# A change to a kernel

A Trainium2 kernel in raw Bass. Each change is traced through the code before it is run; then its result is given, and at the end why.

## The inputs

From the reference program:

~~~python
D_MODEL = 1024
BATCH = 1
SEQ = 1024
DEPTH = 1
GRID_W = 64
CTX_LEN = 256
FOURIER_GROUPS = 4
FOURIER_GROUP_DIM = 128
FOURIER_WIDTH = FOURIER_GROUPS * FOURIER_GROUP_DIM
LRU_WIDTH = D_MODEL
LRU_HEADS = 8
LRU_HEAD_DIM = LRU_WIDTH // LRU_HEADS
CONV_WIDTH = 4
CONV_PAD_LEFT = 1
LRU_C = 8.0
IN_WIDTH = FOURIER_WIDTH + 2 * LRU_WIDTH + 2 * D_MODEL
PEER_HEADS = 8
PEER_KEY_DIM = 256
PEER_HALF_DIM = PEER_KEY_DIM // 2
N_KEYS = 128
N_EXPERTS = N_KEYS * N_KEYS
PEER_TOPK = 16
TOKEN_BLOCK = 128
NORM_EPS = 1e-6
POS_BASE = 10000.0
kernel_name = "hybrid_fourier_rglru_peer_dit_block"
_drawn_inputs = setup_inputs
def setup_inputs(seed: int = 0) -> dict:
    key = jax.random.key(seed)
    ks = jax.random.split(key, 26)
    D, F, R, L = D_MODEL, FOURIER_WIDTH, LRU_WIDTH, DEPTH
    nrm = lambda k, shape, s: jax.random.normal(k, shape, jnp.float32) * s
    a0 = jax.random.uniform(ks[16], (L, 2, R), jnp.float32, 0.9, 0.999)
    return {
        'x': nrm(ks[0], (BATCH, SEQ, D), 1.0),
        'c': nrm(ks[1], (BATCH, D), 1.0),
        'ctx': nrm(ks[2], (BATCH, CTX_LEN, D), 1.0),
        'c_ctx': nrm(ks[3], (D,), 1.0),
        'w_mod': nrm(ks[4], (L, D, 6 * D), D ** -0.5),
        'b_mod': nrm(ks[5], (L, 6 * D), 0.01),
        'norm1_g': 1.0 + nrm(ks[6], (L, D), 0.05),
        'norm2_g': 1.0 + nrm(ks[7], (L, D), 0.05),
        'w_in': nrm(ks[8], (L, D, IN_WIDTH), D ** -0.5),
        'w_fourier': nrm(ks[9], (L, F, D), F ** -0.5),
        'conv_w': nrm(ks[10], (L, CONV_WIDTH, R), CONV_WIDTH ** -0.5),
        'conv_b': nrm(ks[11], (L, R), 0.01),
        'lru_wa': nrm(ks[12], (L, 2, LRU_HEADS, LRU_HEAD_DIM, LRU_HEAD_DIM), LRU_HEAD_DIM ** -0.5),
        'lru_ba': nrm(ks[13], (L, 2, R), 0.01),
        'lru_wx': nrm(ks[14], (L, 2, LRU_HEADS, LRU_HEAD_DIM, LRU_HEAD_DIM), LRU_HEAD_DIM ** -0.5),
        'lru_bx': nrm(ks[15], (L, 2, R), 0.01),
        'lru_lambda': jnp.log(a0) - jnp.log1p(-a0),
        'w_lru_out': nrm(ks[17], (L, R, D), R ** -0.5),
        'w_out': nrm(ks[18], (L, D, D), D ** -0.5),
        'b_out': nrm(ks[19], (L, D), 0.01),
        'peer_wq': nrm(ks[20], (L, D, PEER_HEADS * PEER_KEY_DIM), D ** -0.5),
        'peer_keys': nrm(ks[21], (L, PEER_HEADS, 2, N_KEYS, PEER_HALF_DIM), PEER_HALF_DIM ** -0.5),
        'peer_u': nrm(ks[22], (L, N_EXPERTS, D), D ** -0.5),
        'peer_v': nrm(ks[23], (L, N_EXPERTS, D), 1.0),
        'final_g': 1.0 + nrm(ks[24], (D,), 0.05),
    }
def setup_inputs(seed=0):
    import zlib
    import numpy as np
    out = dict(_drawn_inputs(seed))
    spreads = {}
    factors = {'lru_ba': 6.913, 'lru_bx': 5.173, 'b_out': 3.459}
    for name, (base, spread) in spreads.items():
        noise = np.random.default_rng([zlib.crc32(name.encode()), seed]).standard_normal(out[name].shape)
        drawn = base * np.exp(spread * noise) if base else spread * noise
        out[name] = __import__('jax').numpy.asarray(drawn.astype(out[name].dtype))
    for name, factor in factors.items():
        out[name] = (out[name] * factor).astype(out[name].dtype)
    return out
~~~

## The kernel

This version passes the check below. Parts that the changes do not touch are left out, as marked.

~~~python
import concourse.bass as bass
from concourse import mybir
from contextlib import ExitStack
def build_block(nc, t_in, mod_dram, x1_dram, out):
    f32, bf16, u32 = mybir.dt.float32, mybir.dt.bfloat16, mybir.dt.uint32
    ALU, ACT, AXX = mybir.AluOpType, mybir.ActivationFunctionType, mybir.AxisListType.X
    ds = bass.ds
    P = 128
    T, D = out.shape
    TC = t_in["ctx"].shape[0]
    KD = D // P
    NT = T // P
    NTC = TC // P
    G = t_in["wf"].shape[2]
    R = t_in["lru_gates"].shape[0]
    TA = TC + T
    H = 512
    NH = T // H
    MC = t_in["w_mod"].shape[0]
    PH = t_in["keys"].shape[1] // 2
    NK = t_in["keys"].shape[2]
    TOPK = 16
    RING = 8
    BATCH = 4
    NB = TOPK // BATCH
    END_AT = 2
    AHEAD = 2
    NF = NT // 2
    ME = 4
    EPS = 1e-6
    LRU_C = 8.0
    NEG = -3.0e38
    WSLOT = 3584
    ZX0, ZY0, ZGA0, ZGB0 = G, G + R, G + 2 * R, G + 2 * R + KD
    ctx = ExitStack()
    with ctx:
        def sb(name, shape, dt=f32):
            return ctx.enter_context(nc.sbuf_tensor(name, shape, dt))
        def sem(name):
            return ctx.enter_context(nc.semaphore(name))
        xs = sb("xs", [P, NT, D])
        lru = sb("lru", [P, 9 * 1288])
        hT = sb("hT", [P, KD, TA])
        ybT = sb("ybT", [P, KD, T])
        yT = sb("yT", [P, G, T])
        wgt = sb("wgt", [P, 2 * WSLOT])
        consts = sb("consts", [P, P + TOPK + 1])
        ident, iota, ones = consts[:, 0:P], consts[:, P:P + TOPK], consts[:, P + TOPK:P + TOPK + 1]
        head_vecs = sb("head_vecs", [P, 12, R])
        c_cols = sb("c_cols", [P, KD, 2])
        c_silu = sb("c_silu", [P, KD, 2])
        mod_cols = sb("mod_cols", [P, 4, KD])
        gain1 = sb("gain1", [P, 2, KD])
        lam = sb("lam", [P, 8, 2 * R])
        ssq = sb("ssq", [P, NT + NTC])
        rstd = sb("rstd", [P, NT + NTC])
        zero = sb("zero", [P, P])
        small = sb("small", [P, 8])
        s_sb = sb("s_sb", [P, 2, NK])
        s_rep = sb("s_rep", [P, NK])
        cand = sb("cand", [P, TOPK, TOPK])
        cand_rep = sb("cand_rep", [P, TOPK, TOPK])
        q_sb = sb("q_sb", [P, 2 * P])
        qT_sb = sb("qT_sb", [P, 2, P])
        key_val = sb("key_val", [P, 2, TOPK])
        key_idx = sb("key_idx", [P, 2, TOPK], u32)
        key_idxf = sb("key_idxf", [P, 2, TOPK])
        top_val = sb("top_val", [P, TOPK])
        top_pos = sb("top_pos", [P, TOPK], u32)
        top_ab = sb("top_ab", [P, 2, TOPK], u32)
        top_abf = sb("top_abf", [P, 2, TOPK])
        picked = sb("picked", [P, 2, TOPK])
        top_exp = sb("top_exp", [P, TOPK])
        soft = sb("soft", [P, 4])
        dots = sb("dots", [P, TOPK])
        gact = sb("gact", [P, BATCH])
        wrow = sb("wrow", [P, BATCH])
        diag = sb("diag", [P, BATCH, P])
        idx_stage = sb("idx_stage", [P, TOPK], u32)
        sq_junk = sb("sq_junk", [P, D], bf16)
        pos_row = lru[:, 0:NT * H].rearrange("p (i n) -> p i n", i=NT)
        pos_col = lru[:, 4096:4608]
        dft_mid = lru[0:1, 5632:5632 + H + 1]
        dft_chan = lru[:, 5632 + T:5632 + T + 4 * P]
        dft_fwd, dft_rev = dft_chan[:, 0:2 * P], dft_chan[:, 2 * P:4 * P]
        mod_stage = lru[:, 8192:9216].rearrange("p (b n) -> p b n", b=2)
        mod_sum = lru[:, 9216:10240].rearrange("p (b n) -> p b n", b=2)
        w_mod_ring = ybT[:, :, :].rearrange("p a n -> p (a n)").rearrange("p (b k n) -> p b k n", b=2, k=KD)
        b_mod = [wgt[0:2, u * WSLOT + 3072:(u + 1) * WSLOT] for u in range(2)]
        xhat = yT[:, 0:2, :]
        ctx_raw = yT[:, 2:2 + NTC, :]
        zfT = yT[:, 0:2, :].rearrange("p a n -> p (a n)")[:, 0:T + 1]
        PQ = lru[:, 0:NF * G * 2 * P].rearrange("p (t g n) -> p t g n", t=NF, g=G)
        pq_mid = lru[0:1, 4096:4096 + G * P]
        def wview(u, at, k):
            return wgt[:, u * WSLOT + at:u * WSLOT + at + k * P].rearrange("p (k n) -> p k n", k=k)
        w_a = [wview(u, 0, KD) for u in range(2)]
        w_b = [wview(u, 1024, KD) for u in range(2)]
        w_g = [wview(u, 2048, 4) for u in range(2)]
        w_l = [wview(u, 2048, KD) for u in range(2)]
        w_f = [wview(u, 3072, G) for u in range(2)]
        dft_t = [wgt[:, u * WSLOT + 1024:u * WSLOT + 1024 + 2 * H + 1] for u in range(2)]
        def larr(i):
            return lru[:, i * 1288:i * 1288 + TA]
        zpad = lru[:, 8 * 1288:8 * 1288 + TA + 6]
        ZL = TC + 3
        xc, tmp = larr(0), larr(1)
        rg, ig, ag = [larr(2), larr(3)], [larr(4), larr(5)], [larr(6), larr(7)]
        merged = lru[:, 0:KD * T].rearrange("p (k n) -> p k n", k=KD)
        sig_a, sig_b = lru[:, 8192:9216], lru[:, 9216:10240]
        hT_flat = hT[:, :, :].rearrange("p a n -> p (a n)")
        ybT_flat = ybT[:, :, :].rearrange("p a n -> p (a n)")
        wq_k = [hT_flat[:, k * 2048:(k + 1) * 2048] for k in range(5)] + \
               [ybT_flat[:, k * 2048:(k + 1) * 2048] for k in range(3)]
        keys_T = ybT_flat[:, 6144:8192].rearrange("p (m n) -> p m n", m=2 * PH)
        ring = [lru[:, s * 2 * D:(s + 1) * 2 * D] for s in range(4)] + \
               [xs[:, 2 * s:2 * s + 2, :].rearrange("p a n -> p (a n)") for s in range(4)]
        dot_junk = lru[:, 8192:9216].bitcast(bf16).rearrange("p (b n) -> p b n", b=2)
        eidx = lru[:, 9216:10240].bitcast(u32)
        gates = lru[:, 10240:11264]
        gain2_row, shift2_row, gate2_row, final_row = (yT[:, j, :] for j in range(4))
        h2T = wgt[:, 0:1024].rearrange("p (k n) -> p k n", k=KD)
        h2_next, h2_cur, x1_front, x1_end, acc_sb, norm2_row = (wgt[:, j * D:(j + 1) * D] for j in range(1, 7))
        bank = [ctx.enter_context(nc.psum_tensor(f"bank{i}", [P, H], f32)) for i in range(8)]
        W_LATE = 7
        w_out_k = [wq_k[k][:, D:2 * D] for k in range(5)] + [gate2_row, final_row, h2_cur]
        merged_tile = [lru[:, 8192:8192 + D].rearrange("p (k n) -> p k n", k=KD),
                       wq_k[5][:, D:2 * D].rearrange("p (k n) -> p k n", k=KD)]
        bout_row, gate1_row, mix_tmp = wq_k[6][:, D:2 * D], x1_end, acc_sb
        setup_loaded = sem("setup_loaded")
        x_loaded = sem("x_loaded")
        silu_done = sem("silu_done")
        w_mod_loaded = [sem("w_mod_loaded0"), sem("w_mod_loaded1")]
        b_mod_loaded = [sem("b_mod_loaded0"), sem("b_mod_loaded1")]
        mod_matmul = sem("mod_matmul")
        mod_rows = sem("mod_rows")
        mod_stored = [sem("mod_stored0"), sem("mod_stored1")]
        mod_cols_loaded = sem("mod_cols_loaded")
        pos_added = sem("pos_added")
        pos_row_added = sem("pos_row_added")
        squares = sem("squares")
        means = sem("means")
        roots = sem("roots")
        lam_dve = sem("lam_dve")
        lam_act = sem("lam_act")
        xhat_ready = sem("xhat_ready")
        x_transposed = sem("x_transposed")
        h_act = sem("h_act")
        h_dve = sem("h_dve")
        w_loaded = [sem("w_loaded0"), sem("w_loaded1")]
        gate_w_loaded = [sem("gate_w_loaded0"), sem("gate_w_loaded1")]
        mod_summed = sem("mod_summed")
        mod_late = sem("mod_late")
        dft_loaded = [sem("dft_loaded0"), sem("dft_loaded1")]
        dft_used = sem("dft_used")
# ... lines 156 to 164 left out
        zy_done = sem("zy_done")
        zy_read = sem("zy_read")
        conv_started = sem("conv_started")
        conv_done = sem("conv_done")
        gate_done = sem("gate_done")
        gate_read = sem("gate_read")
        gx_done = sem("gx_done")
        decay_squared = sem("decay_squared")
        norm_ready = sem("norm_ready")
        norm_root = sem("norm_root")
        yb_ready = sem("yb_ready")
        ga_done, ya_done, gb_done, yb_done = sem("ga_done"), sem("ya_done"), sem("gb_done"), sem("yb_done")
        ga_read, gb_read = sem("ga_read"), sem("gb_read")
        ya_read, yb_read = sem("ya_read"), sem("yb_read")
        merge_done = sem("merge_done")
        w_out_loaded = sem("w_out_loaded")
        gate1_loaded = sem("gate1_loaded")
        bout_gated = sem("bout_gated")
        tile_staged = sem("tile_staged")
        bias_added = sem("bias_added")
        mix_done = sem("mix_done")
        x1_ready = sem("x1_ready")
        x1_stored = sem("x1_stored")
        wq_loaded = sem("wq_loaded")
        wq_late_loaded = sem("wq_late_loaded")
        rows_loaded = sem("rows_loaded")
        late_rows_loaded = sem("late_rows_loaded")
        x1_front_loaded = sem("x1_front_loaded")
        x1_carried = sem("x1_carried")
        sq2_done = sem("sq2_done")
        mean2_done = sem("mean2_done")
        root2_done = sem("root2_done")
        h2_ready = sem("h2_ready")
        h2_transposed = sem("h2_transposed")
        h2T_ready = sem("h2T_ready")
        q_done = sem("q_done")
        q_copied = sem("q_copied")
        qT_done = sem("qT_done")
        qT_copied = sem("qT_copied")
        score_done = sem("score_done")
        score_copied = sem("score_copied")
        max_ready = sem("max_ready")
        exp_done = sem("exp_done")
        picks_done = sem("picks_done")
        landed = [sem(f"landed{s}") for s in range(RING)]
        ring_free = sem("ring_free")
        idx_staged = sem("idx_staged")
        dots_done = sem("dots_done")
        diag_done = sem("diag_done")
        acc_done = sem("acc_done")
        acc_copied = sem("acc_copied")
        y_squared = sem("y_squared")
        mean3_done = sem("mean3_done")
        root3_done = sem("root3_done")
        out_ready = sem("out_ready")
        out_stored = sem("out_stored")
        SETUP = 5
        block = ctx.enter_context(nc.Block())
        @block.sync
        def _(sp):
            sp.dma_start(consts[:, :], t_in["consts"]).then_inc(setup_loaded, 16)
            sp.dma_start(c_cols[:, :, :], t_in["c_cols"]).then_inc(setup_loaded, 16)
            sp.dma_start(head_vecs[:, :, :], t_in["head_vecs"]).then_inc(setup_loaded, 16)
            sp.dma_start(dft_mid, t_in["dft_mid"]).then_inc(setup_loaded, 16)
            sp.dma_start(dft_chan, t_in["dft_chan"]).then_inc(setup_loaded, 16)
            def load_mod(c):
                sp.dma_start(w_mod_ring[:, c % 2], t_in["w_mod"][c]).then_inc(w_mod_loaded[c % 2], 16)
            def load_mod_bias(c):
                sp.dma_start(b_mod[c % 2], t_in["b_mod"][:, c * H:(c + 1) * H].to_broadcast([2, H]))\
                    .then_inc(b_mod_loaded[c % 2], 16)
            for c in range(2):
                load_mod(c)
                load_mod_bias(c)
            xv = t_in["x"].rearrange("(i p) n -> p i n", p=P)
            for j in range(2):
                sp.dma_start(xs[:, 4 * j:4 * j + 4, :], xv[:, 4 * j:4 * j + 4, :]).then_inc(x_loaded, 16)
            sp.dma_start(pos_row, t_in["pos_row"].rearrange("(i p) n -> p i n", p=P)).then_inc(x_loaded, 16)
            sp.dma_start(pos_col, t_in["pos_col"]).then_inc(x_loaded, 16)
            sp.dma_start(ctx_raw, t_in["ctx"].rearrange("(i p) n -> p i n", p=P)).then_inc(x_loaded, 16)
            for c in range(ME):
                sp.wait_ge(mod_rows, c + 1)
                sp.dma_start(mod_dram[:, c * H:(c + 1) * H], mod_stage[0:2, c % 2, :]).then_inc(mod_stored[c % 2], 16)
                load_mod(c + 2)
                load_mod_bias(c + 2)
            for u in range(2):
                sp.wait_ge(mod_stored[u], 16 * (ME // 2))
            for j in range(2):
                for r in range(2):
                    sp.dma_start(mod_cols[:, 2 * j + r, :],
                                 mod_dram[r:r + 1, j * D:(j + 1) * D].rearrange("a (k p) -> p (a k)", p=P),
                                 allow_slow_non_contiguous=True)\
                        .then_inc(mod_cols_loaded, 16)
            for u in range(2):
                sp.dma_start(w_a[u], t_in["w_in"][u]).then_inc(w_loaded[u], 16)
                sp.dma_start(dft_t[u], t_in["dft_time"][u]).then_inc(dft_loaded[u], 16)
            for g in range(G):
                if 0 < g < G - 1:
                    sp.wait_ge(zf_done, g)
                    sp.dma_start(w_a[(g + 1) % 2], t_in["w_in"][g + 1]).then_inc(w_loaded[(g + 1) % 2], 16)
                for u in range(2):
                    c = ME + 2 * g + u
                    if c + 2 < MC:
                        sp.wait_ge(mod_summed, c - ME + 1)
                        load_mod(c + 2)
                for u in range(2):
                    c = ME + 2 * g + u
                    sp.wait_ge(mod_late, c - ME + 1)
                    sp.dma_start(mod_dram[0:1, c * H:(c + 1) * H], mod_stage[0:1, u, :]).then_inc(mod_stored[u], 16)
                    if c + 2 < MC:
                        load_mod_bias(c + 2)
            for t in range(2, NF):
                sp.wait_ge(dft_used, t - 1)
                sp.dma_start(dft_t[t % 2], t_in["dft_time"][t]).then_inc(dft_loaded[t % 2], 16)
            def load_head(r, u):
                for dst, at in ((w_a[u], ZX0), (w_b[u], ZY0)):
                    sp.dma_start(dst, t_in["w_in"][ds(r + at, 1)].rearrange("a p k n -> (a p) k n")).then_inc(w_loaded[u], 16)
            def load_gates(r, u):
                sp.dma_start(w_g[u], t_in["lru_gates"][ds(r, 1)].rearrange("a p k n -> (a p) k n"))\
                    .then_inc(gate_w_loaded[u], 16)
            for u in range(2):
                sp.wait_ge(dft_used, NF - 1)
                if u == 1:
                    sp.wait_ge(y_done, G)
                load_head(u, u)
                load_gates(u, u)
            with sp.Fori(1, R // 2) as n:
                for u in range(2):
                    r = 2 * n + u
                    sp.wait_ge(zy_done, r - 1)
                    load_head(r, u)
                    sp.wait_ge(gate_done, 12 * (r - 1))
                    load_gates(r, u)
            def load_merge(d, u):
                for dst, src, at in ((w_a[u], "w_in", ZGA0), (w_f[u], "wf", 0), (w_b[u], "w_in", ZGB0), (w_l[u], "wl", 0)):
                    sp.dma_start(dst, t_in[src][ds(d + at, 1)].rearrange("a p k n -> (a p) k n")).then_inc(w_loaded[u], 16)
            for u in range(2):
                sp.wait_ge(zy_done, R - 1 + u)
                sp.wait_ge(gate_done, 12 * (R - 1 + u))
                load_merge(u, u)
            with sp.Fori(1, KD // 2) as n:
                for u in range(2):
                    sp.wait_ge(yb_done, 2 * n + u - 1)
                    load_merge(2 * n + u, u)
            for u in range(2):
                sp.wait_ge(mod_stored[u], 16 * (MC // 2))
            def load_w_out(k):
                sp.dma_start(w_out_k[k], t_in["w_out"][k * P:(k + 1) * P, :]).then_inc(w_out_loaded, 16)
            def load_wq(k, a, b, loaded):
                sp.dma_start(wq_k[k][:, a:b], t_in["wq"][k * P:(k + 1) * P, a:b]).then_inc(loaded, 16)
            def load_row(dst, src, loaded):
                sp.dma_start(dst, src.to_broadcast([P, D])).then_inc(loaded, 16)
# ... lines 316 to 320 left out
            load_row(gain2_row, mod_dram[0:1, 4 * D:5 * D], rows_loaded)
            load_row(shift2_row, mod_dram[0:1, 3 * D:4 * D], rows_loaded)
            sp.wait_ge(gb_done, KD)
            for k in range(5):
# ... lines 325 to 333 left out
            def store_x1(i):
                sp.wait_ge(x1_ready, i + 3)
                sp.dma_start(x1_dram[i * P:(i + 1) * P, :], xs[:, i, :]).then_inc(x1_stored, 16)
                sp.wait_ge(x1_stored, 16 * (i + 1))
# ... lines 338 to 347 left out
            def store_out(i):
                sp.wait_ge(out_ready, i + 1)
                sp.dma_start(out[ds(i * P, P), :], acc_sb).then_inc(out_stored, 16)
            def fetch_front(i):
                sp.wait_ge(x1_carried, i)
                sp.dma_start(x1_front, x1_dram[ds(i * P, P), :]).then_inc(x1_front_loaded, 16)
# ... lines 354 to 418 left out
        def _(act):
            act.wait_ge(setup_loaded, 16 * SETUP)
            nc.scalar.activation(c_silu[:, :, :], c_cols[:, :, :], ACT.Silu).then_inc(silu_done, 1)
            act.wait_ge(lam_dve, 1)
            nc.scalar.activation(lam[:, 1, :], lam[:, 0, :], ACT.Exp, scale=-1.0).then_inc(lam_act, 1)
# ... lines 424 to 440 left out
            def modulate(t, u, which, col):
                act.wait_ge(x_transposed, t + 1)
                act.nop(nofuse=True)
                for k in range(4):
                    last = nc.scalar.activation(hT[:, k, col], bank[2 * u][:, k * P:(k + 1) * P], ACT.Identity,
                                                scale=gain1[:, which, k:k + 1], bias=mod_cols[:, which, k:k + 1])
                last.then_inc(h_act, 1)
# ... lines 448 to 466 left out
            def copy_zx(r, first=False):
                act.wait_ge(zx_done, r + 1)
                if not first:
                    act.wait_ge(conv_done, r)
                nc.scalar.activation(zpad[:, 1:1 + TC], bank[2][:, 0:TC], ACT.Copy)
                for j in range(NH):
                    last = nc.scalar.activation(zpad[:, ZL + 1 + j * H:ZL + 1 + (j + 1) * H], bank[j][:, :], ACT.Copy)
                last.then_inc(zx_copied, 1)
            def start_conv(r, first=False):
                if not first:
                    act.wait_ge(gx_done, r)
                act.nop(nofuse=True)
                act.drain()
                w0, cb = head_vecs[:, 0, ds(r, 1)], head_vecs[:, 4, ds(r, 1)]
                nc.scalar.activation(xc[:, 0:TC], zpad[:, 0:TC], ACT.Identity, scale=w0, bias=cb)
                nc.scalar.activation(xc[:, TC:TA], zpad[:, ZL:ZL + T], ACT.Identity, scale=w0, bias=cb)\
                    .then_inc(conv_started, 1)
            def gelu_zy(r):
                act.wait_ge(zy_done, r + 1)
                act.nop(nofuse=True)
                yb_r = ybT[:, ds(r, 1), :].rearrange("p a n -> p (a n)")
                for j in range(NH):
                    last = nc.scalar.activation(yb_r[:, j * H:(j + 1) * H], bank[3 + j][:, :], ACT.Gelu_apprx_tanh)
                last.then_inc(zy_read, 1)
# ... lines 491 to 534 left out
            def square_front(i):
                act.wait_ge(x1_front_loaded, 16 * (i + 1))
                nc.scalar.activation(sq_junk[:, :], x1_front, ACT.Square, accum_out=small[:, 0:1]).then_inc(sq2_done, 1)
                act.wait_ge(mean2_done, i + 1)
                nc.scalar.activation(small[:, 1:2], small[:, 1:2], ACT.Sqrt).then_inc(root2_done, 1)
            def copy_h2T(i, b0=2):
                act.wait_ge(h2_transposed, i + 2)
                for j in range(2):
                    last = nc.scalar.activation(h2T[:, 4 * j:4 * j + 4, :].rearrange("p k n -> p (k n)"), bank[b0 + j][:, :],
                                                ACT.Copy)
                last.then_inc(h2T_ready, 1)
            def copy_q(f):
                act.wait_ge(q_done, f + 1)
                nc.scalar.activation(q_sb[:, :], bank[4][:, 0:2 * P], ACT.Copy).then_inc(q_copied, 1)
            def copy_qT(f):
                act.wait_ge(qT_done, f + 1)
                nc.scalar.activation(qT_sb[:, :, :].rearrange("p a n -> p (a n)"), bank[5][:, 0:2 * P], ACT.Copy)\
                    .then_inc(qT_copied, 1)
            def soft_exp(f):
                act.wait_ge(max_ready, f + 1)
                nc.scalar.activation(top_exp[:, :], top_val[:, :], ACT.Exp, bias=soft[:, 0:1],
                                     accum_out=soft[:, 1:2]).then_inc(exp_done, 1)
            def weigh(j, b):
                act.wait_ge(dots_done, NB * j + b + 1)
                nc.scalar.activation(gact[:, :], dots[:, b * BATCH:(b + 1) * BATCH], ACT.Gelu_apprx_tanh)
                act.drain()
                for k in range(BATCH):
                    nc.scalar.activation(wrow[:, k:k + 1], gact[:, k:k + 1], ACT.Copy,
                                         scale=gates[:, ds(j * TOPK + b * BATCH + k, 1)])
                act.drain()
                for k in range(BATCH):
                    act.wait_ge(ring_free, j * TOPK + b * BATCH + k + 1 + RING - BATCH)
                    nc.scalar.activation(diag[:, k, :], ident, ACT.Copy, scale=wrow[:, k:k + 1]).then_inc(diag_done, 1)
            def copy_acc(i):
                act.wait_ge(acc_done, i + 1)
                act.wait_ge(out_stored, 16 * (i + 1))
                act.nop(nofuse=True)
                for h in range(2):
                    last = nc.scalar.activation(acc_sb[:, h * H:(h + 1) * H], bank[h][:, :], ACT.Copy)
                last.then_inc(acc_copied, 1)
            def root_end(i):
                act.wait_ge(mean3_done, i + 1)
                nc.scalar.activation(small[:, 4:5], small[:, 4:5], ACT.Sqrt).then_inc(root3_done, 1)
            def head(j, front):
                f = j + AHEAD
                weigh(j, 0)
                if front:
                    copy_q(f)
                weigh(j, 1)
                if front:
                    copy_qT(f)
                weigh(j, 2)
                weigh(j, 3)
                if front:
                    soft_exp(f)
            def tile_body(i, first, last):
                if not first:
                    copy_acc(i - 1)
                with act.Fori(0, END_AT) as h:
                    head(i * PH + h, True)
                if not first:
                    root_end(i - 1)
                with act.Fori(END_AT, PH - AHEAD) as h:
                    head(i * PH + h, True)
                if not last:
                    square_front(i + 1)
                    copy_h2T(i + 1)
                with act.Fori(PH - AHEAD, PH) as h:
                    head(i * PH + h, not last)
            square_front(0)
            copy_h2T(0, 4)
# ... lines 606 to 618 left out
        def _(dve):
            TT, TS, STT = nc.vector.tensor_tensor, nc.vector.tensor_scalar, nc.vector.scalar_tensor_tensor
            dve.wait_ge(setup_loaded, 16 * SETUP)
            nc.vector.memset(zero[:, :], 0.0)
            lam_in = head_vecs[:, 9:11, :].rearrange("p a r -> p (a r)")
            STT(lam[:, 0, :], lam_in, -1.0, lam_in, ALU.mult, ALU.max).then_inc(lam_dve, 1)
# ... lines 625 to 646 left out
            def mod_row(c):
                dve.wait_ge(mod_matmul, c + 1)
                dve.wait_ge(b_mod_loaded[c % 2], 16 * (c // 2 + 1))
                if c >= 2:
                    dve.wait_ge(mod_stored[c % 2], 16)
                TT(mod_stage[0:2, c % 2, :], bank[c % 2][0:2, :], b_mod[c % 2], ALU.add).then_inc(mod_rows, 1)
# ... lines 653 to 666 left out
            def normalise(u, xin, col):
                TS(xhat[:, u, :], xin, rstd[:, col], None, ALU.mult).then_inc(xhat_ready, 1)
            def normalise_latent(i, u):
                normalise(u, xs[:, ds(i, 1), :].rearrange("p a n -> p (a n)"), ds(i, 1))
            def modulate(t, u, which, col):
                dve.wait_ge(x_transposed, t + 1)
                for k in range(4, KD):
                    last = TS(hT[:, k, col], bank[2 * u + 1][:, (k - 4) * P:(k - 3) * P], gain1[:, which, k:k + 1],
                              mod_cols[:, which, k:k + 1], ALU.mult, ALU.add)
                last.then_inc(h_dve, 1)
# ... lines 677 to 695 left out
            with dve.Fori(0, G) as g:
                for u in range(2):
                    dve.wait_ge(w_mod_loaded[u], 16 * (g + ME // 2 + 1))
                    TS(mod_sum[:, u, :], w_mod_ring[:, u, 0, :], c_silu[:, 0, 0:1], None, ALU.mult)
                    for k in range(1, KD):
                        dve.drain()
                        last = STT(mod_sum[:, u, :], w_mod_ring[:, u, k, :], c_silu[:, k, 0:1], mod_sum[:, u, :],
                                   ALU.mult, ALU.add)
                    last.then_inc(mod_summed, 1)
# ... lines 705 to 712 left out
                for u in range(2):
                    dve.wait_ge(mod_stored[u], 16 * (g + ME // 2))
                    dve.wait_ge(b_mod_loaded[u], 16 * (g + ME // 2 + 1))
                    TT(mod_stage[0:1, u, :], bank[2 + u][0:1, :], b_mod[u][0:1, :], ALU.add).then_inc(mod_late, 1)
            for g in range(G):
# ... lines 718 to 725 left out
            def convolve(r):
                dve.wait_ge(conv_started, r + 1)
                for k in range(1, 4):
                    wk = head_vecs[:, k, ds(r, 1)]
                    STT(xc[:, 0:TC], zpad[:, k:k + TC], wk, xc[:, 0:TC], ALU.mult, ALU.add)
                    last = STT(xc[:, TC:TA], zpad[:, ZL + k:ZL + k + T], wk, xc[:, TC:TA], ALU.mult, ALU.add)
                    if k < 3:
                        dve.drain()
                last.then_inc(conv_done, 1)
                dve.drain()
# ... lines 736 to 783 left out
            def residual(i):
                u = i % 2
                dve.wait_ge(mix_done, i + 3)
                for j in range(2):
                    TT(mix_tmp[:, j * H:(j + 1) * H], bank[2 * u + j][:, :], gate1_row[:, j * H:(j + 1) * H], ALU.mult)
                dve.drain()
                dve.wait_ge(bias_added, i + 1)
                TT(xs[:, i, :], xs[:, i, :], mix_tmp, ALU.add).then_inc(x1_ready, 1)
                dve.drain()
            def front_norm(i):
                dve.wait_ge(sq2_done, i + 1)
                TS(small[:, 1:2], small[:, 0:1], 1.0 / D, EPS, ALU.mult, ALU.add).then_inc(mean2_done, 1)
                dve.wait_ge(root2_done, i + 1)
                nc.vector.reciprocal(small[:, 2:3], small[:, 1:2])
                dve.drain()
                dve.wait_ge(h2_transposed, i + 1)
                STT(h2_next, x1_front, small[:, 2:3], gain2_row, ALU.mult, ALU.mult)
                dve.drain()
                TT(h2_next, h2_next, shift2_row, ALU.add).then_inc(h2_ready, 1)
            def top16(vals, rep, val_out, idx_out):
                nc.vector.max(val_out[:, 0:8], vals)
                dve.drain()
                nc.vector.max_index(idx_out[:, 0:8], val_out[:, 0:8], vals)
                nc.vector.match_replace(out=rep, in_to_replace=val_out[:, 0:8], in_values=vals, imm_value=NEG)
                dve.drain()
                nc.vector.max(val_out[:, 8:16], rep)
                dve.drain()
                nc.vector.max_index(idx_out[:, 8:16], val_out[:, 8:16], rep)
            def pick_keys(f):
                dve.wait_ge(score_done, f + 1)
                nc.vector.tensor_copy(s_sb[:, :, :].rearrange("p a n -> p (a n)"), bank[6][:, 0:2 * NK])\
                    .then_inc(score_copied, 1)
                dve.drain()
                for p in range(2):
                    top16(s_sb[:, p, :], s_rep[:, :], key_val[:, p, :], key_idx[:, p, :])
                dve.drain()
# ... lines 820 to 848 left out
            def dot_batch(j, b):
                for k in range(b * BATCH, (b + 1) * BATCH):
                    dve.wait_ge(landed[k % RING], 16 * (TOPK // RING * j + k // RING + 1))
                    last = STT(dot_junk[:, k % 2, :], ring[k % RING][:, 0:D], 1.0, h2_cur, ALU.mult, ALU.mult,
                               accum_out=dots[:, k:k + 1])
                    if k % BATCH == BATCH - 1:
                        last.then_inc(dots_done, 1)
                    if k % 2:
                        dve.drain()
            def finish(i):
                dve.wait_ge(acc_copied, i + 2)
                TT(acc_sb, acc_sb, gate2_row, ALU.mult)
                dve.drain()
                TT(acc_sb, acc_sb, x1_end, ALU.add)
                dve.drain()
                STT(dot_junk[:, 0, :], acc_sb, 1.0, acc_sb, ALU.mult, ALU.mult, accum_out=small[:, 3:4])
                dve.drain()
                TS(small[:, 4:5], small[:, 3:4], 1.0 / D, EPS, ALU.mult, ALU.add).then_inc(mean3_done, 1)
                dve.wait_ge(root3_done, i + 1)
                nc.vector.reciprocal(small[:, 5:6], small[:, 4:5])
                dve.drain()
                STT(acc_sb, acc_sb, small[:, 5:6], final_row, ALU.mult, ALU.mult).then_inc(out_ready, 1)
            def head(j, front):
                for b in range(NB - 1):
                    dot_batch(j, b)
                if front:
                    pick_keys(j + AHEAD)
                dot_batch(j, NB - 1)
                if front:
                    pick_experts(j + AHEAD)
            def tile_body(i, first, last):
                nc.vector.tensor_copy(h2_cur, h2_next)
                dve.drain()
                with dve.Fori(0, END_AT) as h:
                    head(i * PH + h, True)
                if not first:
                    finish(i - 1)
                nc.vector.tensor_copy(x1_end, x1_front).then_inc(x1_carried, 1)
                dve.drain()
                with dve.Fori(END_AT, PH - AHEAD) as h:
                    head(i * PH + h, True)
                if not last:
                    front_norm(i + 1)
                with dve.Fori(PH - AHEAD, PH) as h:
                    head(i * PH + h, not last)
            residual(0)
            residual(1)
            front_norm(0)
            for i in range(2, NT // 2 + 1):
                residual(i)
            for f in range(AHEAD):
                pick_keys(f)
                pick_experts(f)
                residual(NT // 2 + 1 + f)
            residual(NT - 1)
            tile_body(0, True, False)
            dve.wait_ge(late_rows_loaded, 16 * 2)
            with dve.Fori(1, NT - 1) as i:
                tile_body(i, False, False)
            tile_body(NT - 1, False, True)
            finish(NT - 1)
        @block.tensor
        def _(pe):
            mm = nc.tensor.matmul
            pe.wait_ge(silu_done, 1)
            for c in range(ME):
                u = c % 2
                pe.wait_ge(w_mod_loaded[u], 16 * (c // 2 + 1))
                if c >= 2:
                    pe.wait_ge(mod_rows, c - 1)
                for k in range(KD):
                    last = mm(bank[u][0:2, :], c_silu[:, k, :], w_mod_ring[:, u, k, :], start=(k == 0), stop=(k == KD - 1))
                last.then_inc(mod_matmul, 1)
            pe.wait_ge(mod_rows, ME)
            def transpose_tile(t, u):
                pe.wait_ge(xhat_ready, t + 1)
                for k in range(KD):
                    last = nc.tensor.transpose(bank[2 * u + k // 4][:, (k % 4) * P:(k % 4 + 1) * P],
                                               xhat[:, u, k * P:(k + 1) * P], ident)
                last.then_inc(x_transposed, 1)
            for u in range(2):
                transpose_tile(u, u)
            with pe.Fori(1, (NT + NTC) // 2) as n:
                for u in range(2):
                    t = 2 * n + u
                    pe.wait_ge(h_act, t - 1)
                    pe.wait_ge(h_dve, t - 1)
                    transpose_tile(t, u)
            pe.wait_ge(h_act, NT + NTC)
            pe.wait_ge(h_dve, NT + NTC)
            def project(dst, w, cols, k_n=KD, src=hT):
                for k in range(k_n):
                    last = mm(dst, w[:, k, :], src[:, k, cols], start=(k == 0), stop=(k == k_n - 1))
                return last
            with pe.Fori(0, G // 2) as n:
                for u in range(2):
                    g = 2 * n + u
                    pe.wait_ge(w_loaded[u], 16 * (n + 1))
                    for j in range(NH):
                        last = project(bank[j][:, :], w_a[u], slice(TC + j * H, TC + (j + 1) * H))
                    last.then_inc(zf_done, 1)
                    pe.wait_ge(mod_summed, 2 * g + 2)
                    for v in range(2):
                        mm(bank[2 + v][0:1, :], ones, mod_sum[:, v, :], start=True, stop=True)
                    pe.wait_ge(zf_copied, 2 * g + 2)
                    mm(bank[6][0:1, 2 * P:3 * P], zfT[:, T:T + 1], dft_fwd[:, 0:P], start=True, stop=True)
                    for t in range(NF):
                        mm(bank[4 + t][:, 0:2 * P], zfT[:, t * P:(t + 1) * P], dft_fwd, start=True, stop=False)
                        last = mm(bank[4 + t][:, 0:2 * P], zfT[:, H + t * P:H + (t + 1) * P], dft_rev,
                                  start=False, stop=True)
                    last.then_inc(pq_done, 1)
                    pe.wait_ge(pq_copied, 2 * g + 2)
            pe.wait_ge(mod_late, MC - ME)
            for t in range(NF):
                pe.wait_ge(dft_loaded[t % 2], 16 * (t // 2 + 1))
                dft = dft_t[t % 2]
                for g in range(G):
                    even, odd = bank[2 * g], bank[2 * g + 1]
                    p_t, q_t = PQ[:, t, g, 0:P], PQ[:, t, g, P:2 * P]
                    mid = pq_mid[:, g * P:(g + 1) * P]
                    mm(even[:, :], p_t, dft[:, 0:H], start=(t == 0), stop=False)
                    if t == NF - 1:
                        mm(even[:, :], mid, dft_mid[:, 0:H], start=False, stop=True)
                        mm(odd[:, 0:1], mid, dft_mid[:, H:H + 1], start=False, stop=False)
                    if t > 0:
                        mm(odd[:, 0:1], p_t, dft[:, H:H + 1], start=False, stop=False)
                    last = mm(odd[:, :], q_t, dft[:, H + 1:2 * H + 1], start=(t == 0), stop=(t == NF - 1))
                    if t == 0:
                        last = mm(odd[:, 0:1], p_t, dft[:, H:H + 1], start=False, stop=False)
                    if t == NF - 1:
                        last.then_inc(y_done, 1)
                if t < NF - 1:
                    last.then_inc(dft_used, 1)
            pe.wait_ge(y_copied, 2)
            def project_zx(r, u, loads):
                pe.wait_ge(w_loaded[u], 16 * (G // 2) + 32 * loads)
                pe.wait_ge(zx_copied, r + 1)
                project(bank[2][:, 0:TC], w_a[u], slice(0, TC))
                for j in range(NH):
                    last = project(bank[j][:, :], w_a[u], slice(TC + j * H, TC + (j + 1) * H))
                last.then_inc(zx_done, 1)
            def project_zy(r, u):
                pe.wait_ge(zy_read, r + 1)
                for j in range(NH):
                    last = project(bank[3 + j][:, :], w_b[u], slice(TC + j * H, TC + (j + 1) * H))
                last.then_inc(zy_done, 1)
            def lru_gates(r, u, loads):
                pe.wait_ge(gate_w_loaded[u], 16 * loads)
                pe.wait_ge(conv_done, r + 1)
                for m in range(4):
                    for p, (a, b) in enumerate([(0, TC), (TC, TC + H), (TC + H, TA)]):
                        pe.wait_ge(gate_read, 12 * r + 3 * m + p + 1)
                        mm(bank[5 + p][:, 0:b - a], w_g[u][:, m, :], xc[:, a:b], start=True, stop=True)\
                            .then_inc(gate_done, 1)
            project_zx(0, 0, 1)
# ... lines 1004 to 1014 left out
            def project_ga(d, u, n):
                pe.wait_ge(w_loaded[u], 16 * (G // 2) + 32 * (R // 2) + 64 * (n + 1))
                pe.wait_ge(ga_read, d + 1)
                for j in range(NH):
                    last = project(bank[j][:, :], w_a[u], slice(TC + j * H, TC + (j + 1) * H))
                last.then_inc(ga_done, 1)
            def merge_chunk(d, u, n_next=None):
# ... lines 1022 to 1024 left out
                last.then_inc(ya_done, 1)
                pe.wait_ge(gb_read, d + 1)
                for j in range(NH):
                    last = project(bank[4 + j][:, :], w_b[u], slice(TC + j * H, TC + (j + 1) * H))
                last.then_inc(gb_done, 1)
                if n_next is not None:
                    project_ga(d + 1, 1 - u, n_next)
                pe.wait_ge(yb_read, d + 1)
                pe.wait_ge(yb_ready, R + 1)
                for j in range(NH):
                    last = project(bank[6 + j][:, :], w_l[u], slice(j * H, (j + 1) * H), R, ybT)
                last.then_inc(yb_done, 1)
            pe.wait_ge(zx_copied, R + 1)
            project_ga(0, 0, 0)
            lru_gates(R - 1, 1, R // 2)
            pe.wait_ge(zy_read, R + 1)
            pe.wait_ge(gate_read, 12 * R + 3)
            pe.nop(nofuse=True)
            with pe.Fori(0, KD // 2 - 1) as n:
                for u in range(2):
                    merge_chunk(2 * n + u, u, n + u)
            merge_chunk(KD - 2, 0, KD // 2 - 1)
            merge_chunk(KD - 1, 1)
            pe.wait_ge(w_out_loaded, 16 * KD)
            pe.wait_ge(ga_read, KD + 1)
            pe.wait_ge(ya_read, KD + 1)
            def mix_half(i, u, j):
                if j == 0:
                    pe.wait_ge(tile_staged, i + 1)
                    pe.wait_ge(x1_ready, i + 1)
                for k in range(KD):
                    last = mm(bank[2 * u + j][:, :], merged_tile[u][:, k, :], w_out_k[k][:, j * H:(j + 1) * H],
                              start=(k == 0), stop=(k == KD - 1))
                if j == 1:
                    last.then_inc(mix_done, 1)
            with pe.Fori(0, NT // 4) as n:
                for u in range(2):
                    for j in range(2):
                        mix_half(2 * n + u, u, j)
            def transpose_h2(i, b0=2):
                pe.wait_ge(h2_ready, i + 1)
                pe.wait_ge(h2T_ready, i + 1)
                for k in range(KD):
                    last = nc.tensor.transpose(bank[b0 + k // 4][:, (k % 4) * P:(k % 4 + 1) * P],
                                               h2_next[:, k * P:(k + 1) * P], ident)
                last.then_inc(h2_transposed, 1)
            def query(f, h):
                pe.wait_ge(q_copied, f + 1)
                for k in range(KD):
                    last = mm(bank[4][:, 0:2 * P], h2T[:, k, :], wq_k[k][:, ds(h * 2 * P, 2 * P)],
                              start=(k == 0), stop=(k == KD - 1))
                last.then_inc(q_done, 1)
            def query_T(f):
                pe.wait_ge(q_copied, f + 2)
                pe.wait_ge(qT_copied, f + 1)
                for p in range(2):
                    last = nc.tensor.transpose(bank[5][:, p * P:(p + 1) * P], q_sb[:, p * P:(p + 1) * P], ident)
                last.then_inc(qT_done, 1)
            def scores(f, h):
                pe.wait_ge(qT_copied, f + 2)
                pe.wait_ge(score_copied, f + 1)
                for p in range(2):
                    last = mm(bank[6][:, p * NK:(p + 1) * NK], qT_sb[:, p, :],
                              keys_T[:, ds(2 * h + p, 1), :].rearrange("p a n -> p (a n)"), start=True, stop=True)
                last.then_inc(score_done, 1)
            def acc_edge(start):
                for c in range(2):
                    last = mm(bank[c][:, :], zero[:, :], shift2_row[:, c * H:(c + 1) * H], start=start, stop=not start,
                              skip_group_check=True)
                return last
            def add_rows(j, b):
                for k in range(b * BATCH, (b + 1) * BATCH):
                    pe.wait_ge(diag_done, TOPK * j + k + 1)
                    for c in range(2):
                        last = mm(bank[c][:, :], diag[:, k % BATCH, :], ring[k % RING][:, D + c * H:D + (c + 1) * H],
                                  start=False, stop=False, skip_group_check=True)
                    last.then_inc(ring_free, 1)
            def head(j, front, h):
                f = j + AHEAD
                if front:
                    query(f, h)
                add_rows(j, 0)
                if front:
                    query_T(f)
                add_rows(j, 1)
                if front:
                    scores(f, h)
                add_rows(j, 2)
                add_rows(j, 3)
            def tile_body(i, last, first=False):
                pe.wait_ge(acc_copied, i + 1)
                acc_edge(True)
                if first:
                    with pe.Fori(0, PH // 2 - AHEAD) as h:
                        head(h, True, h + AHEAD)
                    pe.wait_ge(wq_late_loaded, 16 * W_LATE)
                    pe.nop(nofuse=True)
                with pe.Fori(PH // 2 - AHEAD if first else 0, PH - AHEAD) as h:
                    head(i * PH + h, True, h + AHEAD)
                if not last:
                    transpose_h2(i + 1)
                    pe.wait_ge(h2T_ready, i + 3)
                    pe.nop(nofuse=True)
                with pe.Fori(0, AHEAD) as h:
                    head(i * PH + PH - AHEAD + h, not last, h)
                acc_edge(False).then_inc(acc_done, 1)
            pe.wait_ge(gb_read, KD + 1)
            pe.wait_ge(yb_read, KD + 1)
            transpose_h2(0, 4)
            mix_half(NT // 2, 0, 0)
            pe.wait_ge(h2T_ready, 2)
            pe.wait_ge(wq_loaded, 16 * (KD + 1))
            query(0, 0)
            mix_half(NT // 2, 0, 1)
            query_T(0)
            mix_half(NT // 2 + 1, 1, 0)
            scores(0, 0)
            query(1, 1)
            mix_half(NT // 2 + 1, 1, 1)
            query_T(1)
            mix_half(NT // 2 + 2, 0, 0)
            scores(1, 1)
            mix_half(NT // 2 + 2, 0, 1)
            for j in range(2):
                mix_half(NT - 1, 1, j)
            pe.wait_ge(x1_ready, NT + 2)
            tile_body(0, False, first=True)
            with pe.Fori(1, NT - 1) as i:
                tile_body(i, False)
            tile_body(NT - 1, True)
def kernel(**inputs):
    import numpy as np
    import concourse.bacc as bacc
    from concourse import mybir as my
    from concourse.bass_utils import run_bass_kernel_spmd as run
    P, GRID_W, TOPK = 128, 64, 16
    x = inputs["x"][0]
    T, D = x.shape
    KD = D // P
    cc = np.ascontiguousarray
    def cols(a):
        a = np.asarray(a)
        return np.moveaxis(a.reshape(a.shape[:-1] + (a.shape[-1] // P, P)), -1, 0)
    def chunks(w, width):
        k, n = w.shape
        return cc(w.reshape(k // P, P, n // width, width).transpose(2, 1, 0, 3))
    nf = D // 4
    omega = 1.0 / (10000.0 ** (np.arange(nf, dtype=np.float64) / nf))
    er = np.repeat(np.arange(T // GRID_W), GRID_W)[:, None] * omega[None]
    ec = np.tile(np.arange(GRID_W), P // GRID_W)[:, None] * omega[None]
# ... lines 1175 to 1179 left out
    iota = np.tile(np.arange(TOPK), (P, 1))
# ... lines 1181 to 1183 left out
    A = {
# ... lines 1185 to 1192 left out
        "c_cols": np.stack([cols(inputs["c"][0]), cols(inputs["c_ctx"])], axis=2),
        "w_mod": chunks(inputs["w_mod"][0], 512), "b_mod": inputs["b_mod"],
        "head_vecs": cols(np.stack([cw[0], cw[1], cw[2], cw[3], cb, ba[0], bx[0], ba[1], bx[1], lm[0], lm[1],
                                    inputs["norm1_g"][0]])),
# ... lines 1197 to 1205 left out
    A = {k: cc(v) for k, v in A.items()}
    nc = bacc.Bacc("TRN2", target_bir_lowering=False, num_devices=1)
    t_in = {k: nc.dram_tensor("in_" + k, v.shape, my.dt.from_np(v.dtype), kind="ExternalInput").ap() for k, v in A.items()}
    out = nc.dram_tensor("out_tokens", (T, D), my.dt.float32, kind="ExternalOutput").ap()
    mod_dram = nc.dram_tensor("modulation_rows", (2, 6 * D), my.dt.float32, kind="Internal").ap()
    x1_dram = nc.dram_tensor("x1_tokens", (T, D), my.dt.float32, kind="Internal").ap()
    build_block(nc, t_in, mod_dram, x1_dram, out)
    r = run(nc, [{"in_" + k: v for k, v in A.items()}], core_ids=[0])
    return r.results[0]["out_tokens"].reshape(1, T, D)
~~~

## The check

Each version is built for the chip and then run in the instruction-level simulator with its race detector on. The run must end, and the outputs must be finite and agree with the reference within bounds. A version can fail by a data race, a semaphore race, a deadlock, NaN or inf, wrong values, a read of memory that it has not written, or a refusal by the build. The simulator fills memory that was never written with NaN and refuses most reads of bytes that still belong to an earlier tile.

## Change 1, to the kernel above

~~~diff
--- before.py
+++ after.py
@@ -78,6 +78,7 @@
         diag = sb("diag", [P, BATCH, P])
         idx_stage = sb("idx_stage", [P, TOPK], u32)
         sq_junk = sb("sq_junk", [P, D], bf16)
+        zero_bf = zero[:, :].bitcast(bf16)
         pos_row = lru[:, 0:NT * H].rearrange("p (i n) -> p i n", i=NT)
         pos_col = lru[:, 4096:4608]
         dft_mid = lru[0:1, 5632:5632 + H + 1]
@@ -86,6 +87,9 @@
         mod_stage = lru[:, 8192:9216].rearrange("p (b n) -> p b n", b=2)
         mod_sum = lru[:, 9216:10240].rearrange("p (b n) -> p b n", b=2)
         w_mod_ring = ybT[:, :, :].rearrange("p a n -> p (a n)").rearrange("p (b k n) -> p b k n", b=2, k=KD)
+        w_mod_first = hT[:, :, :].rearrange("p a n -> p (a n)")[:, 0:2 * KD * H].rearrange("p (b k n) -> p b k n", b=2, k=KD)
+        def w_mod_place(c):
+            return w_mod_first[:, c - 2] if c in (2, 3) else w_mod_ring[:, c % 2]
         b_mod = [wgt[0:2, u * WSLOT + 3072:(u + 1) * WSLOT] for u in range(2)]
         xhat = yT[:, 0:2, :]
         ctx_raw = yT[:, 2:2 + NTC, :]
@@ -228,13 +232,14 @@
             sp.dma_start(dft_mid, t_in["dft_mid"]).then_inc(setup_loaded, 16)
             sp.dma_start(dft_chan, t_in["dft_chan"]).then_inc(setup_loaded, 16)
             def load_mod(c):
-                sp.dma_start(w_mod_ring[:, c % 2], t_in["w_mod"][c]).then_inc(w_mod_loaded[c % 2], 16)
+                sp.dma_start(w_mod_place(c), t_in["w_mod"][c]).then_inc(w_mod_loaded[c % 2], 16)
             def load_mod_bias(c):
                 sp.dma_start(b_mod[c % 2], t_in["b_mod"][:, c * H:(c + 1) * H].to_broadcast([2, H]))\
                     .then_inc(b_mod_loaded[c % 2], 16)
-            for c in range(2):
+            for c in range(ME):
                 load_mod(c)
-                load_mod_bias(c)
+                if c < 2:
+                    load_mod_bias(c)
             xv = t_in["x"].rearrange("(i p) n -> p i n", p=P)
             for j in range(2):
                 sp.dma_start(xs[:, 4 * j:4 * j + 4, :], xv[:, 4 * j:4 * j + 4, :]).then_inc(x_loaded, 16)
@@ -244,8 +249,9 @@
             for c in range(ME):
                 sp.wait_ge(mod_rows, c + 1)
                 sp.dma_start(mod_dram[:, c * H:(c + 1) * H], mod_stage[0:2, c % 2, :]).then_inc(mod_stored[c % 2], 16)
-                load_mod(c + 2)
                 load_mod_bias(c + 2)
+                if c >= 2:
+                    load_mod(c + 2)
             for u in range(2):
                 sp.wait_ge(mod_stored[u], 16 * (ME // 2))
             for j in range(2):
@@ -917,7 +923,7 @@
                 if c >= 2:
                     pe.wait_ge(mod_rows, c - 1)
                 for k in range(KD):
-                    last = mm(bank[u][0:2, :], c_silu[:, k, :], w_mod_ring[:, u, k, :], start=(k == 0), stop=(k == KD - 1))
+                    last = mm(bank[u][0:2, :], c_silu[:, k, :], w_mod_place(c)[:, k, :], start=(k == 0), stop=(k == KD - 1))
                 last.then_inc(mod_matmul, 1)
             pe.wait_ge(mod_rows, ME)
             def transpose_tile(t, u):
@@ -1088,9 +1094,9 @@
                               keys_T[:, ds(2 * h + p, 1), :].rearrange("p a n -> p (a n)"), start=True, stop=True)
                 last.then_inc(score_done, 1)
             def acc_edge(start):
-                for c in range(2):
-                    last = mm(bank[c][:, :], zero[:, :], shift2_row[:, c * H:(c + 1) * H], start=start, stop=not start,
-                              skip_group_check=True)
+                for c in range(4):
+                    last = mm(bank[c // 2][:, (c % 2) * 2 * P:(c % 2 + 1) * 2 * P], zero_bf[:, 0:P], zero_bf,
+                              start=start, stop=not start, skip_group_check=True)
                 return last
             def add_rows(j, b):
                 for k in range(b * BATCH, (b + 1) * BATCH):
~~~

### Trace

1. The hunks in order.
 - `zero_bf`: a bf16 view of `zero` (128 fp32 columns become 256 bf16 columns).
 - `w_mod_first`: a view of `hT`, columns 0:8192. `w_mod_place(c)` sends chunks 2 and 3 there and every other chunk to `w_mod_ring[:, c % 2]`.
 - `load_mod` uses `w_mod_place`. Its semaphore remains `w_mod_loaded[c % 2]`.
 - The opening loop now issues four `load_mod` calls, with biases only for chunks 0 and 1.
 - The ME loop issues the bias first, then `load_mod(c + 2)` only for c of 2 and 3.
 - The PE modulation matmul reads `w_mod_place(c)`.
 - `acc_edge` issues four bf16 matmuls of 256 columns each into banks 0 and 1, in place of two fp32 matmuls of 512.

2. Shapes and bounds. `hT` holds KD * TA = 8 * 1280 = 10240 fp32 per partition, and `2 * KD * H` is 2 * 8 * 512 = 8192, so the view fits. `w_mod_first[:, 0]` and `[:, 1]` are each [128, 8, 512], the same shape as a ring half. `[:, k, :]` then gives [128, 512], the old moving shape. No new SBUF tensor is allocated.

3. Does every chunk arrive once? The opening loop loads 0, 1, 2, 3. The ME loop at c=2 loads 4 into ring half 0, and at c=3 loads 5 into ring half 1. The later G loop loads from c = ME + 2g + u plus 2, so 6 onwards. The totals are unchanged: `w_mod_loaded[0]` receives 16 each from 0, 2 and 4, which is the 48 of the vector wait `16 * (g + ME // 2 + 1)` at g=0. No count is missing, so no deadlock arises here.

4. Can the load of chunk 4 overwrite chunk 0 while it is being read? It follows `sp.wait_ge(mod_rows, 3)`. That count needs `mod_matmul` at 3, so the matmuls of chunks 0, 1 and 2 are complete. Chunk 5 follows `mod_rows` at 4, after chunk 1 was read. Both overwrites are ordered.

5. Can `hT` be overwritten by the modulated activations while chunk 2 or 3 is still in use? The printed writers are the two `modulate` functions, each behind `x_transposed`. PE issues the first `transpose_tile` only after `pe.wait_ge(mod_rows, ME)`, which follows the matmul of chunk 3. That matmul in turn waited for `w_mod_loaded[1]` at 32, the full sum of chunks 1 and 3. The chunk 2 matmul waited for 32 on slot 0, where chunk 4 cannot yet be in flight. The reuse of `hT` therefore closes.

6. Biases: `load_mod_bias(c + 2)` still follows `mod_rows` c + 1, so `b_mod[c % 2]` has been read by `mod_row(c)`. Only one bias load per slot is in flight, and the wait `16 * (c // 2 + 1)` belongs to exactly that load.

7. The same question for the weights: which increments can meet the first wait on `w_mod_loaded[0]`? SP issues, with no wait between them, `load_mod(0)` then +16 on slot 0, `load_mod(1)` then +16 on slot 1, `load_mod(2)` then +16 on slot 0, and `load_mod(3)` then +16 on slot 1. PE at c=0 executes `pe.wait_ge(w_mod_loaded[u], 16 * (c // 2 + 1))`, that is slot 0 at 16. Two loads, chunk 0 and chunk 2, are then in flight on that one semaphore.

8. Is the first 16 necessarily chunk 0's? Each load is [128, 8, 512], spread over 16 DMA engines, each adding +1 for its own share. Suppose 12 engines have finished chunk 0 and four of those have also finished chunk 2. The semaphore reads 12 + 4 = 16 while four shares of chunk 0 are still missing. The Trainium skill's DMA page describes exactly this case: two DMAs in flight that share a semaphore let the wait pass early, and one queue of one issuing engine does not make completion FIFO. Sharing the SP queue therefore gives no order.

9. Was that situation closed before? The old code issued `load_mod(2)` only after `sp.wait_ge(mod_rows, 1)`, which follows PE's passing of the 16 wait. The value 16 could come only from chunk 0. The change removes that separation. The same applies to slot 1: chunk 1 and chunk 3 are both in flight when PE at c=1 waits for 16 on `w_mod_loaded[1]`. The waits for 32 at c=2 and c=3 are sound, being full sums.

10. Does some other wait hold PE until both loads have landed? Before c=0 PE has only `pe.wait_ge(silu_done, 1)`, which descends from `setup_loaded`, the five small loads issued earlier. `c >= 2` guards the `mod_rows` wait, so it does not apply. Nothing printed orders chunk 2's increments after PE's first wait. The wait is ambiguous from program structure alone, and the matmul's read of ring half 0 is then unordered with the tail of chunk 0's write.

11. Does other printed code use partial waits with several loads in flight on one semaphore? `setup_loaded` is waited at its total of 80, and `w_loaded` in the head phase rises by 32 for two loads and is waited at the whole 32. The merge phase loads four and waits for 64. `landed` has one semaphore per ring slot. The printed multi-load waits are full sums, so nothing there makes the new partial wait safe. The `x_loaded` waits are in omitted lines and do not bear on this.

12. `acc_edge`: c = 0, 1 cover bank 0 columns 0:256 and 256:512, and c = 2, 3 cover bank 1. With `start=True` the second matmul clears the written bits of the whole bank, including those of columns 0:256. Does that lose data? Those columns hold zero, and `add_rows` with `start=False` first overwrites them, then accumulates. Overwriting gives the same value as adding to zero. The closing edge adds zero over all 512 columns with bits set.

13. Operand legality in `acc_edge`: both operands are bf16 in SBUF, the stationary one is 128 columns, and the fp32 output is 256 columns within one bank. fp32 zero bits are bf16 zeros. `zero` is memset at the start of the vector stream, long before `residual`, and `x1_ready` at NT + 2 is waited on by PE before the first `tile_body`. Dropping the read of `shift2_row` removes a reader only, so it adds no hazard.

14. Weighing: buffers, counts and the zero-matmul rewrite hold. The remaining fault is met at the very first modulation matmul: `w_mod_loaded[0]` at 16 can be met by increments of chunk 0 or chunk 2, and slot 1 repeats it. It is structural on every schedule, whereas the stale read behind it depends on timing. The forecast is a semaphore race, with a data race on the ring half as its close companion.

Verdict before the run: it fails with a semaphore race (chance of passing: 6 in 100).

### Result

The version failed with a semaphore race.

~~~text
SemaphoreRace: PE (I-5006) waits for semaphore $103 w_mod_loaded0 >= 16, which can be met by SP (I-57) (incremented it to 16) and also by SP (I-61) (incremented it to 32): on hardware the wait may pass after either.
~~~

## Trying a fix

Steps 7 to 9 found this fault. Semaphore $103, `w_mod_loaded0`, is waited on at 16 by PE (I-5006); SP (I-57) is `load_mod(0)` and SP (I-61) is `load_mod(2)`. Chunks 2 and 3 need semaphores of their own, since slot 1 has the same flaw.

~~~diff
--- before.py
+++ after.py
@@ -136,4 +136,7 @@
         silu_done = sem("silu_done")
         w_mod_loaded = [sem("w_mod_loaded0"), sem("w_mod_loaded1")]
+        w_mod_early = [sem("w_mod_early0"), sem("w_mod_early1")]
+        def w_mod_sem(c):
+            return w_mod_early[c - 2] if c in (2, 3) else w_mod_loaded[c % 2]
         b_mod_loaded = [sem("b_mod_loaded0"), sem("b_mod_loaded1")]
         mod_matmul = sem("mod_matmul")
@@ -233,5 +236,5 @@
             sp.dma_start(dft_chan, t_in["dft_chan"]).then_inc(setup_loaded, 16)
             def load_mod(c):
-                sp.dma_start(w_mod_place(c), t_in["w_mod"][c]).then_inc(w_mod_loaded[c % 2], 16)
+                sp.dma_start(w_mod_place(c), t_in["w_mod"][c]).then_inc(w_mod_sem(c), 16)
             def load_mod_bias(c):
                 sp.dma_start(b_mod[c % 2], t_in["b_mod"][:, c * H:(c + 1) * H].to_broadcast([2, H]))\
@@ -702,5 +705,5 @@
             with dve.Fori(0, G) as g:
                 for u in range(2):
-                    dve.wait_ge(w_mod_loaded[u], 16 * (g + ME // 2 + 1))
+                    dve.wait_ge(w_mod_loaded[u], 16 * (g + ME // 2))
                     TS(mod_sum[:, u, :], w_mod_ring[:, u, 0, :], c_silu[:, 0, 0:1], None, ALU.mult)
                     for k in range(1, KD):
@@ -920,5 +923,5 @@
             for c in range(ME):
                 u = c % 2
-                pe.wait_ge(w_mod_loaded[u], 16 * (c // 2 + 1))
+                pe.wait_ge(w_mod_sem(c), 16)
                 if c >= 2:
                     pe.wait_ge(mod_rows, c - 1)
~~~

Each of the first four chunks is now the only load that its 16 can come from until PE has passed that wait. Chunks 4 and 5 raise `w_mod_loaded` to 32, which the vector wait asks for at g=0; chunk 6 follows `mod_summed`. The risks are two more semaphores, a left-out use of the old counts or of `hT`, and `acc_edge`. All look small. Chance of passing: 88 in 100.

The patched version passed the check.

The run confirms that the change works with two semaphores more, and shows no left-out line that needed the old counts; the patched version was not run on a chip. The patch cures the fault and gives up no overlap and no part of the change. That I-57 and I-61 are `load_mod(0)` and `load_mod(2)` is likely from the issue order, not printed. The `hT` placement and `acc_edge` passed together.

## Why change 1 failed

The deciding rule is that a wait for at least a count is ambiguous when an increment it does not count can help meet it in place of one it does count, and is ordered neither after the wait nor after the increments it does count. The message reports a case of it, and the Trainium skill's DMA page supports it. `sp.wait_ge(mod_rows, c + 1)` before `load_mod(c + 2)` had supplied that order. A chip could multiply a partly loaded chunk 0 and get wrong modulation rows (not run).

The trace in hindsight. The forecast before the run was right. Steps 7 to 10 decided it: two loads on slot 0, PE's wait at 16, and `silu_done` as the only earlier PE wait.

Step 5 is false in "The printed writers are the two `modulate` functions". `load_wq` and `load_w_out` also write `hT`, since `wq_k[0]` to `wq_k[4]` and their halves in `w_out_k` are views of `hT_flat`. Those loads belong to the late weight phase, so the reuse of `hT` still closes.

The patched version keeps both the placement of chunks 2 and 3 in `hT` and the bf16 `acc_edge`. Its pass bears out the conclusions of steps 5, 12 and 13 for the simulator.

To carry over. When a change issues more DMA loads on a semaphore ahead of a wait, check that the increments the wait does not count are ordered after the wait, or after the increments that it counts; either order is enough. A separate destination buffer does not separate the increments.
